# A change to a kernel

A Trainium2 kernel in raw Bass. Each change is traced through the code before it is run; then its result is given, and at the end why.

## The inputs

From the reference program:

~~~python
D_MODEL = 1024
BATCH = 1
SEQ = 256
DEPTH = 2
HEAD_DIM = 64
A_Q_HEADS = 8
A_KV_HEADS = 2
A_BLOCK = 128
WINDOW = 128
ROPE_THETA = 10000.0
B_HEADS = 8
GRID_W = 64
NA_MAX_KH = 8
NA_KW = 16
NA_QBLOCK_W = 16
NA_SPAN_W = 2 * NA_KW
A_Q_DIM = A_Q_HEADS * HEAD_DIM
A_KV_DIM = A_KV_HEADS * HEAD_DIM
B_DIM = B_HEADS * HEAD_DIM
ATTN_IN = A_Q_DIM + 2 * A_KV_DIM + 3 * B_DIM
ATTN_OUT = A_Q_DIM + B_DIM
SSM_D_INNER = 2 * D_MODEL
SSM_HEAD_DIM = 64
SSM_HEADS = SSM_D_INNER // SSM_HEAD_DIM
SSM_GROUPS = 8
SSM_STATE = 128
SSM_CONV = 5
SSM_CHUNK = 128
SSM_CONV_DIM = SSM_D_INNER + 2 * SSM_GROUPS * SSM_STATE
SSM_IN = SSM_D_INNER + SSM_CONV_DIM + 2 * SSM_HEADS
D_FF = 4 * D_MODEL
DN_ALPHA = (2 * DEPTH) ** 0.25
DN_BETA = (8 * DEPTH) ** -0.25
LN_EPS = 1e-5
RMS_EPS = 1e-5
NEG_INF = -1e30
N_ATTN_LAYERS = (DEPTH + 1) // 2
N_SSM_LAYERS = DEPTH // 2
EPS = 1e-6
BLOCK_Q = 128
RET_HEADS = 4
RET_DK = 64
RET_DV = 128
RET_CHUNK = 128
FOX_HEADS = 4
FOX_DH = 128
MLA_HEADS = 4
def setup_inputs(seed=0):
    out = dict(first_inputs(seed))
    for name, value in second_inputs(seed + 1).items():
        if name != "x":
            out[name + "_2"] = value
    return out
def setup_inputs(seed=0):
    import zlib
    import numpy as np
    out = dict(_drawn_inputs(seed))
    spreads = {}
    factors = {'attn_sink': 8.0,
     'attn_rpb': 5.934,
     'ssm_conv_b': 3.34,
     'ssm_D': 3.925,
     'mla_q_norm_g_2': 8.0,
     'mla_kv_norm_g_2': 5.379,
     'gate_b_2': 8.0,
     'router_grp_b_2': 5.941,
     'router_exp_b_2': 8.0}
    for name, (base, spread) in spreads.items():
        noise = np.random.default_rng([zlib.crc32(name.encode()), seed]).standard_normal(out[name].shape)
        drawn = base * np.exp(spread * noise) if base else spread * noise
        out[name] = __import__('jax').numpy.asarray(drawn.astype(out[name].dtype))
    for name, factor in factors.items():
        out[name] = (out[name] * factor).astype(out[name].dtype)
    return out
~~~

## The kernel

This version passes the check below. Parts that the changes do not touch are left out, as marked.

~~~python
from contextlib import ExitStack
import numpy as np
import concourse.bass as bass
from concourse import mybir
F32 = mybir.dt.float32
I32 = mybir.dt.int32
ALU = mybir.AluOpType
ACT = mybir.ActivationFunctionType
AX = mybir.AxisListType.X
P = 128
T = 256
D = 1024
# ... lines 13 to 26 left out
    def at(self, *key):
        if self.counting:
            return []
        return self.known[key]
class Counted:
    def then_inc(self, sem, n=1):
        return self
# ... lines 34 to 39 left out
class Engine:
# ... lines 41 to 43 left out
    def stage(self, name):
        self.sem = f"{self.name}_{name}"
    def wait_ge(self, *events):
        need = {}
        for ev in events:
            for sem, value in ev if isinstance(ev, list) else [ev] if ev else []:
                need[sem] = max(need.get(sem, 0), value)
        for sem, value in need.items():
            if self.past.get(sem, 0) < value:
                self.past[sem] = value
                self.e.wait_ge(self.sems[sem], value)
    def then_inc(self, ins, *keys):
        self.n[self.sem] = self.n.get(self.sem, 0) + 1
        ins.then_inc(self.sems[self.sem], 1)
        ev = (self.sem, self.n[self.sem])
        for key in keys:
            self.board.put(key if isinstance(key, tuple) else (key,), ev)
        return ev
# ... lines 62 to 68 left out
    def mm(self, o, lhsT, rhs, start, stop):
        return self.e.matmul(o, lhsT=lhsT, rhs=rhs, start=start, stop=stop, skip_group_check=True)
# ... lines 71 to 74 left out
    def ts(self, o, i, s1, s2, op0, op1=None):
# ... lines 76 to 80 left out
    def tt(self, o, a, b, op):
        return self.e.tensor_tensor(o, a, b, op)
    def cp(self, o, i):
        if self.name == "act":
            return self.e.copy(o, i)
        return self.e.tensor_copy(o, i)
# ... lines 87 to 90 left out
class Places:
# ... lines 92 to 98 left out
    def take(self, key, hold=False):
# ... lines 100 to 107 left out
    def drop(self, key):
        self.turn.append(self.home[key])
    def of(self, key):
        return self.bufs[self.home.get(key, 0)]
class Arena:
    def __init__(self, ap, size):
        self.ap, self.size, self.pos = ap, size, 0
    def get(self, *shape):
        n = 1
        for s in shape:
            n *= s
        a = self.ap[:, self.pos:self.pos + n]
        self.pos += n
        assert self.pos <= self.size, (self.pos, self.size)
        if len(shape) == 2:
            a = a.rearrange("p (a b) -> p a b", a=shape[0])
        if len(shape) == 3:
            a = a.rearrange("p (a b c) -> p a b c", a=shape[0], b=shape[1])
        return a
def build(nc, d, out, consts):
    with ExitStack() as ctx:
        board = Board()
        at = board.at
        def sb(name, shape, dt=F32):
            return ctx.enter_context(nc.sbuf_tensor(name, shape, dt))
        psb = [ctx.enter_context(nc.psum_tensor(f"ps{i}", [P, 512], F32))[:, :] for i in range(8)]
        banks = Places(psb)
# ... lines 135 to 137 left out
        XT = XTGB[:, 0:2048].rearrange("p (c t) -> p c t", c=8)
# ... lines 139 to 142 left out
        FIRST = ("maska", "ropec", "ropes")
# ... lines 144 to 147 left out
        ASZ = 32072
        TOP = ASZ - 3 * SLAB
        arena = Arena(sb("arena", [P, ASZ])[:, :], ASZ)
        arena.pos = ASZ - sum(consts[name] for name in FIRST)
        for name in FIRST:
            C[name] = arena.get(consts[name])
        BLOCK1 = ASZ - sum(consts[name] for name in FIRST)
# ... lines 155 to 159 left out
        for name in ("x0", "x1", "aq0", "aq1", "aq2", "aq3", "ident", "rope", "consts", "c", "pos", "gb", "sink", "maska", "ssmp", "late", "keep", "half0", "half1", "half2", "half3", "ada_b", "cols", "mod", "gate_b",
                     "fox_fb", "mla_g", "abias", "router_b", "rw", "srow", "se0", "se1", "se2", "out"):
            sems[name] = ctx.enter_context(nc.semaphore("s_" + name))
        for i in range(NRING + 6):
            sems[f"ring{i}"] = ctx.enter_context(nc.semaphore(f"s_ring{i}"))
        for e in ("pe", "act", "dve", "pool"):
            for st in STAGES:
                sems[f"{e}_{st}"] = ctx.enter_context(nc.semaphore(f"s_{e}_{st}"))
        for e in ("pe", "act", "pool"):
            for l in range(2):
                sems[f"{e}_gen{l}"] = ctx.enter_context(nc.semaphore(f"s_{e}_gen{l}"))
        for l in range(2):
            for j in range(3):
                sems[f"gen{l}_w{j}"] = ctx.enter_context(nc.semaphore(f"s_gen{l}_w{j}"))
            sems[f"gen{l}_x"] = ctx.enter_context(nc.semaphore(f"s_gen{l}_x"))
# ... lines 175 to 177 left out
        def load(sp, key, src, kc, n, hold=False):
            i, was = ring.take(key, hold)
            if was is not None:
                sp.wait_ge(at("free", was))
            shape[key] = (kc, n)
            sp.landed(sp.e.dma_start(ring.bufs[i][:, 0:kc * n], src), f"ring{i}", ("w", key))
        def slab(sp, key, name, off, kc, n, hold=False):
            load(sp, key, d[name][off:off + P * kc * n].rearrange("(p f) -> p f", p=P), kc, n, hold)
        def slabs_in_halves(sp, keys, name, offs, kc, n, by_chunk, sem):
            place = {}
            for h in range(2):
                for j, (key, off) in enumerate(zip(keys, offs)):
                    if h == 0:
                        place[key], was = ring.take(key)
                        if was is not None:
                            sp.wait_ge(at("free", was))
# ... lines 194 to 204 left out
        def load_behind_halves(sp, keys, name, offs, kc, n):
            place = {}
            for h in range(2):
                for key, off in zip(keys, offs):
# ... lines 209 to 212 left out
                    sp.wait_ge(at("free" if h else "free half", was))
# ... lines 214 to 216 left out
        def weights(key):
            kc, n = shape[key]
            return ring.of(key)[:, 0:kc * n].rearrange("p (c n) -> p c n", c=kc)
        def bank(pe, *key, hold=False):
            i, was = banks.take(key, hold)
            if was is not None:
                pe.wait_ge(at("read", *was))
            return psb[i]
        def ps_of(*key):
            return banks.of(key)
        def bcast(src):
            return src.partition_broadcast(P)
        def gemm_t1(pe, key, s, n, t, ready=None, kcs=8, xt=XT, mid=None):
            w = weights(s)
# ... lines 231 to 238 left out
            pe.then_inc(ins, (*key, t), *([("free", s)] if t else []))
# ... lines 240 to 242 left out
        def gemm_f(pe, key, s, nf, kcs=8, xt=XT, also=None, mid=None):
            w = weights(s)
            for f in range(0, nf, 2):
# ... lines 246 to 253 left out
                pe.then_inc(ins, (*key, f // 2), *([("free", s)] if f == nf - 2 else []))
# ... lines 255 to 265 left out
        def turned(e, key, t, dst, n, done):
            for c0 in range(0, n, 4):
                m = min(4, n - c0)
                e.wait_ge(at(*key, t, c0))
                ins = e.cp(dst[:, c0:c0 + m, t * P:(t + 1) * P],
                           ps_of(*key, t, c0)[:, 0:m * P].rearrange("p (a b) -> p a b", a=m))
                e.then_inc(ins, ("read", *key, t, c0), *([done] if c0 + m == n else []))
# ... lines 273 to 313 left out
        def norm_v(v, n, t, k):
# ... lines 315 to 322 left out
            return v.then_inc(v.ts(X[:, t, :], X[:, t, :], lmv[:, t, 0:1], lrs[:, t:t + 1], ALU.subtract, ALU.mult),
# ... lines 324 to 336 left out
        def rstd(pool, o, before, *done):
            pool.wait_ge(before, at("half"))
            return pool.then_inc(pool.tt(o, o, C["half"][:, 0:o.shape[-1]], ALU.pow), *done)
# ... lines 340 to 343 left out
        def rope(v, ps, nh, ctab, stab, outs, tmp, reads, done):
# ... lines 345 to 348 left out
            s1 = stab[:, 0:32].unsqueeze(1).to_broadcast([P, nh, 32])
            s2 = stab[:, 32:64].unsqueeze(1).to_broadcast([P, nh, 32])
            v.then_inc(v.tt(a, ps, cb, ALU.mult), *reads)
            v.then_inc(v.tt(b[:, :, 0:32], ps[:, :, 32:64], s1, ALU.mult), *reads)
            k = v.then_inc(v.tt(b[:, :, 32:64], ps[:, :, 0:32], s2, ALU.mult), *reads)
            v.wait_ge(k)
            for o in outs:
                k = v.then_inc(v.tt(o, a, b, ALU.add), *done)
# ... lines 357 to 360 left out
        def in_pool(pool):
# ... lines 362 to 372 left out
            pool.landed(pool.e.dma_start(posi, d["positions"]), "pos", "pos")
            next_gb(pool, "ln1_g", "ln1_b", 0, 0, "ln1")
            for i in range(3):
                for j, name in enumerate(("_g", "_b")):
                    pool.landed(pool.e.dma_start(lncol[:, i, j, :], d[("ln1", "ln2")[i % 2] + name][i // 2:i // 2 + 1, :]
                                                 .rearrange("a (q c) -> (a q) c", c=8)), "cols", "lncol")
            for l in range(2):
                for j, name in enumerate(("norm1_g", "norm2_g")):
# ... lines 381 to 392 left out
        def x_half_turned(e, t, c0):
            e.wait_ge(at("xt", 0, t, c0))
            ins = e.cp(XT[:, c0:c0 + 4, t * P:(t + 1) * P], ps_of("xt", 0, t, c0).rearrange("p (a b) -> p a b", a=4))
# ... lines 396 to 401 left out
        arena.pos = 0
        qT, kT = arena.get(4, T), arena.get(2, T)
        qbT, kbT = arena.get(4, T), arena.get(4, T)
        vA, vB = arena.get(2, P), arena.get(2, 512)
# ... lines 406 to 408 left out
        rot_tmp = arena.get(1024)
        a_s = [arena.get(512) for _ in range(4)]
        a_p = [arena.get(512) for _ in range(4)]
# ... lines 412 to 420 stand in the diff
            shape["aq"] = (8, 512)
            src = d["attn_w_in"][0:P * SLAB].rearrange("(p f) -> p f", p=P)
            for j in range(4):
                f = slice(j * 1024, (j + 1) * 1024)
                if j == 3:
                    sp.landed(sp.e.dma_start(X[:, 1, :], d["x"][P:T, :]), "x1", ("x0", 1))
                sp.landed(sp.e.dma_start(ring.bufs[i][:, f], src[:, f]), f"aq{j}", ("aq w", j))
            slab(sp, "akv", "attn_w_in", P * 4096, 8, 256)
            for j in range(3):
                slab(sp, f"ab{j}", "attn_w_in", P * (6144 + 4096 * j), 8, 512)
            sp.landed(sp.e.dma_start(abias, d["attn_bias"].rearrange("(p h f) -> p h f", p=P, h=8)), "abias", "abias")
            slab(sp, "ao0", "attn_w_out", 0, 4, 1024)
# ... lines 433 to 438 stand in the diff
        def attn_pe(pe):
            pe.stage("attn")
            w = weights("aq")
            for t in range(2):
# ... lines 443 to 447 left out
                    ins = pe.mm(ps, XT[:, c, t * P:(t + 1) * P], w[:, c, :], c == 0, c == 7)
                pe.then_inc(ins, ("aq", t), *([("free", "aq")] if t else []))
            gemm_t(pe, ("akv",), "akv", 256)
# ... lines 451 to 467 stand in the diff
                pe.wait_ge(at("w", "ao0"), *[at("aOT", c) for c in range(4)])
                for c in range(4):
                    ins = pe.mm(ps, OT[:, c, q // 2 * P:(q // 2 + 1) * P], w[:, c, q % 2 * 512:(q % 2 + 1) * 512],
                                c == 0, False)
                pe.then_inc(ins, ("ao a", q), *([("free", "ao0")] if q == 3 else []))
            def out_b(q, cs, before_2=None):
                w = weights("ao1")
                pe.wait_ge(at("w", "ao1"))
                t, n = q // 2, q % 2
                for c in cs:
                    if c == 2 and before_2:
                        before_2()
                    pe.wait_ge(at("aOT", 4 + c))
                    ins = pe.mm(ps_of("ao", q), OT[:, 4 + c, t * P:(t + 1) * P], w[:, c, n * 512:(n + 1) * 512],
                                False, c == 3)
                if cs[-1] == 3 and n == 1:
                    pe.then_inc(ins, ("ao", t), *([("free", "ao1")] if t else []))
            def scores(i):
                if i < 4:
                    qa, ka = qT[:, i, :], kT[:, i // 2, :]
# ... lines 488 to 494 stand in the diff
                        p0 = slice(64 * j, 64 * j + 64)
                        ins = pe.mm(ps[j][:, t * T:(t + 1) * T], qa[p0, t * P:(t + 1) * P], ka[p0, :], True, True)
                        if t:
                            pe.then_inc(ins, ("as", 2 * i + j))
            def turn_p(h):
                p_ = a_p[h % 4]
                ps = bank(pe, "at", h)
                pe.wait_ge(at("ap", h))
                for (t, kc, c0) in AB:
                    ins = pe.e.transpose(ps[:, kc * T + t * P:kc * T + (t + 1) * P], p_[:, c0:c0 + P], C["ident"])
# ... lines 505 to 511 stand in the diff
                        if i < 4:
                            va = vA[:, :, 64 * (h // 4):64 * (h // 4) + 64]
                        else:
                            va = vB[:, :, 64 * (h - 8):64 * (h - 8) + 64]
                        pe.wait_ge(at("apt", h))
                        ins = pe.mm(ps[64 * j:64 * j + 64, 0:T], va[:, kc, :], a_pt[h % 4][:, kc * T:(kc + 1) * T],
                                    kc == 0, kc == 1)
# ... lines 519 to 528 stand in the diff
                if i:
                    apply(i - 1)
# ... lines 531 to 539 stand in the diff
            out_b(3, (0, 1, 2, 3), lambda: turn_rows(pe, 1, 0, X, at("x", 1, 0)))
            for q in range(4):
                banks.drop(("ao", q))
        def attn_act(act):
            act.stage("attn")
            act.wait_ge(at("c"))
            act.then_inc(act.act(csil, small[:, 44:52], ACT.Silu), "csil")
            for t in range(2):
                act.wait_ge(at("akv", t), at("ak rope read", t))
# ... lines 549 to 562 stand in the diff
                if h >= 4:
                    act.wait_ge(at("at", h - 4))
                for t in range(2):
                    act.then_inc(act.act(p_[:, t * T:(t + 1) * T], s[:, t * T:(t + 1) * T], ACT.Exp,
# ... lines 567 to 570 left out
            def copy_pt(h):
# ... lines 572 to 574 left out
                act.then_inc(act.cp(a_pt[h % 4], ps_of("at", h)), ("apt", h), ("read", "at", h))
            def heads_out(i):
                act.wait_ge(at("av", i))
# ... lines 578 to 585 stand in the diff
                between(BETWEEN[i][0])
                if i:
                    heads_out(i - 1)
                between(BETWEEN[i][1])
# ... lines 590 to 594 left out
        def attn_dve(v):
# ... lines 596 to 600 left out
            k = None
            for t in range(2):
                v.wait_ge(at("aq", t), k)
# ... lines 604 to 609 stand in the diff
                k = rope(v, ps_of("akv", t)[:, 0:128].rearrange("p (h x) -> p h x", h=2), 2,
                         C["ropec"][:, t * 64:t * 64 + 64], C["ropes"][:, t * 64:t * 64 + 64],
                         [kv[:, :, 0, :], kv[:, :, 1, :]], rot_tmp, [("ak rope read", t)], [("ak rope", t)])
# ... lines 613 to 643 left out
                                    ALU.mult), ("ap", h))
            for i in range(AP):
                for h in (2 * i, 2 * i + 1):
# ... lines 647 to 652 stand in the diff
                k = add_rows(v, ("ao",), t)
                norm_v(v, 1, t, k)
                norm_turned(v, 1, t)
# ... lines 656 to 661 left out
        def ada_piece(v, l, s, acc):
            w = weights(("ada", l, s))
# ... lines 664 to 668 left out
            for c in range(1, 8):
                v.wait_ge(k)
                k = v.then_inc(v.stt(m_, w[:, c, :], csil[:, c:c + 1], m_, ALU.mult, ALU.add),
                               *([("ada", l, s), ("free", ("ada", l, s))] if c == 7 else []))
        def ada_dve(v, l, n, acc, ab):
            for s in PIECES[l][n]:
                ada_piece(v, l, s, acc)
            if n == 7:
                v.wait_ge(at("ada mm", l, 2), at("ada_b", l))
                for j in range(4):
                    o = slice(32 * j, 32 * j + 3)
                    v.then_inc(v.tt(modc[l][o, :], ps_of("ada", l)[o, :], ab[o, :], ALU.add), ("modc", l),
                               ("read", "ada", l))
        def ada_pe(pe, l, n, acc):
            for r in range(3):
                if n < 2 or 4 * r + 3 not in PIECES[l][n - 2]:
                    continue
                ps = bank(pe, "ada", l, hold=True) if r == 0 else ps_of("ada", l)
# ... lines 687 to 690 left out
                if r == 2:
                    banks.drop(("ada", l))
        def ada_b_pool(pool, l, ab):
            rows = d["ada_b"][12 * l:12 * l + 12, :].rearrange("(r j) n -> j r n", j=4)
            for j in range(4):
                pool.landed(pool.e.dma_start(ab[32 * j:32 * j + 3, :], rows[j]), "ada_b", ("ada_b", l))
# ... lines 697 to 701 left out
        def blocks_b(l, s):
            w = weights(("m2", l, s))
# ... lines 704 to 723 left out
        def mlp_pe(pe, l, n, hT, h0, acc, turn_0, sA, sB):
# ... lines 725 to 735 left out
            def plain(ps, q, start, mid=None):
                w = weights(("m2", l, NS))
# ... lines 738 to 745 left out
            for s in range(NS):
                a11, a12, a21, a22 = blocks_a(hT, s)
                b11, b12, b21, b22 = blocks_b(l, s)
                s1, s2, s3, s4_ = sA[s % 2]
                t1, t2, t3, t4 = sB
                pairs = {1: (a11, b11), 2: (a12, b21), 3: (s4_, b22), 4: (a22, t4), 5: (s1, t1), 6: (s2, t2), 7: (s3, t3)}
                last = s == NS - 1
                pe.wait_ge(at("w", ("m2", l, s)), at("h", l, s))
                for k in ORDER[last]:
                    ps = ps_of("P", l, k) if s else bank(pe, "P", l, k, hold=True)
                    a, b = pairs[k]
# ... lines 757 to 762 left out
                    pe.then_inc(ins, ("P done", l, s, k), *([("free", ("m2", l, s))] if k == 3 else []),
# ... lines 764 to 766 left out
            ps = bank(pe, "mo", l, hold=True)
            for k in ORDER[1]:
                banks.drop(("P", l, k))
            if l == 0:
                turn_0()
            pe.then_inc(plain(ps, 3, True, turn_0 if l else None), ("free", ("m2", l, NS)), ("mo", l))
            banks.drop(("mo", l))
        def mlp_act(act, l, hT, h0, sU):
# ... lines 775 to 790 left out
            act.then_inc(act.cp(sU, ps_of("P", l, 1)), ("P1", l), ("read", "P", l, 1))
        def block_sums(v, l, s, hT, sA, sB):
            a11, a12, a21, a22 = blocks_a(hT, s)
            b11, b12, b21, b22 = blocks_b(l, s)
            s1, s2, s3, s4_ = sA[s % 2]
# ... lines 796 to 799 left out
            if s >= 2:
                v.wait_ge(at("P done", l, s - 2, 6))
            k = v.then_inc(v.tt(s1, a21, a22, ALU.add), ("S", l, s))
            v.wait_ge(k)
            k = v.then_inc(v.tt(s2, s1, a11, ALU.subtract), ("S", l, s))
            v.then_inc(v.tt(s3, a11, a21, ALU.subtract), ("S", l, s))
            v.wait_ge(k)
            v.then_inc(v.tt(s4_, a12, s2, ALU.subtract), ("S", l, s))
            v.wait_ge(at("w", ("m2", l, s)), at("P done", l, s - 1, 5) if s else at("ada mm", l, 2))
            k1 = v.then_inc(v.tt(t1, b12, b11, ALU.subtract), ("T", l, s, 5))
            if s:
                v.wait_ge(at("P done", l, s - 1, 7))
            v.then_inc(v.tt(t3, b22, b12, ALU.subtract), ("T", l, s, 7))
            v.wait_ge(k1, at("P done", l, s - 1, 6) if s else None)
            k2 = v.then_inc(v.tt(t2, b22, t1, ALU.subtract), ("T", l, s, 6))
            v.wait_ge(k2, at("P done", l, s - 1, 4) if s else None)
            v.then_inc(v.tt(t4, b21, t2, ALU.subtract), ("T", l, s, 4), ("free", ("m2", l, s)))
# ... lines 817 to 843 left out
        def mlp_dve(v, l, hT, acc, ab, sA, sB):
            for s in range(8):
                if s == 7:
                    ada_dve(v, l, s, acc, ab)
# ... lines 848 to 852 left out
                if s < 7:
                    if l and s == 1:
                        gain_dve(v, 0)
                    ada_dve(v, l, s, acc, ab)
# ... lines 857 to 863 left out
        arena.pos = 0
        hT0 = arena.get(32, T)
        acc_at = arena.pos
        acc0 = [arena.get(512) for _ in range(8)]
        ab_at = arena.pos
        ab0, modc[0] = arena.get(512), arena.get(512)
        h0_at = arena.pos
# ... lines 871 to 918 left out
        arena.pos = 0
# ... lines 920 to 927 left out
        s_pos = arena.pos
        s_u = [arena.get(2, 260) for _ in range(2)]
        s_v = [arena.get(2, T) for _ in range(2)]
        s_tok = arena.get(2, 512)
        CONV = [2, 3, 0, 1] + list(range(4, 16))
        arena.pos = s_pos
        s_cb = [arena.get(768) for _ in range(2)]
        s_E = [arena.get(2, 768) for _ in range(3)]
        assert arena.pos <= BLOCK1
# ... lines 937 to 980 left out
        def z_chunk(pe, f):
# ... lines 982 to 987 left out
            pe.then_inc(ins, ("z", f), *([("free", s)] if f % 4 == 3 else []))
        def so_part(pe, s, q):
# ... lines 990 to 996 left out
            if q == 3:
                pe.then_inc(ins, ("free", ("so", s)), *([("so", 1)] if s == 3 else []))
            elif s == 3 and q == 1:
                pe.then_inc(ins, ("so", 0))
        def ssm_pe(pe):
# ... lines 1002 to 1052 left out
            def apply(i):
# ... lines 1054 to 1062 left out
                pe.then_inc(ins, ("sy", i), *([("free", "scan")] if i == SP - 1 else []))
# ... lines 1064 to 1091 left out
        def ssm_act(act):
            act.stage("ssm")
            act.wait_ge(at("u0"), at("ssmp"))
            for t in range(2):
                act.wait_ge(at("st", t))
                act.then_inc(act.cp(s_tok[:, t, :], ps_of("st", t)), "s tok", ("read", "st", t))
# ... lines 1098 to 1101 left out
            for n, i in enumerate(CONV):
# ... lines 1103 to 1107 left out
                k = act.then_inc(act.cp(u[:, :, 2:258], two(ps_of("sw", s, fp))), ("read", "sw", s, fp))
# ... lines 1109 to 1120 left out
                if n == 8:
                    act.wait_ge(at("arow mm"))
                    act.then_inc(act.cp(arow[0:32, :], ps_of("arow")[0:32, 0:T]), "arow", ("read", "arow"))
# ... lines 1124 to 1127 left out
            def z_out(f):
                act.wait_ge(at("z", f))
                return act.then_inc(act.cp(zT[:, f, :], ps_of("z", f)[:, 0:T]), ("read", "z", f))
# ... lines 1131 to 1166 left out
        def ssm_dve(v):
# ... lines 1168 to 1193 left out
            for n, i in enumerate(CONV):
# ... lines 1195 to 1202 left out
                if n == 8:
# ... lines 1204 to 1206 left out
                    k = v.then_inc(v.cp(bcol, ps[:, :, 1, :]), "cols", ("read", "acol"))
                    v.wait_ge(k, at("cols"), at("arow mm"))
                    v.then_inc(v.tt(scol, bcol, ncol, ALU.subtract), "scol")
# ... lines 1210 to 1240 left out
            def norm_a(g):
                z2, x2 = zT[:, 2 * g:2 * g + 2, :], xcT[:, 2 * g:2 * g + 2, :]
                v.wait_ge(at("y", 2 * g), at("y", 2 * g + 1), at("z silu", g // 2))
                v.then_inc(v.tt(z2, x2, z2, ALU.mult), ("yz", g))
# ... lines 1245 to 1275 left out
        arena.pos = 0
# ... lines 1277 to 1285 left out
        arena.pos = xbase + 12 * T
# ... lines 1287 to 1356 left out
        def mlp1_dve(v):
            v.stage("mlp1")
            v.wait_ge(at("XT", 3, 1), at("pos"), at("consts"))
            k = v.then_inc(v.cp(posf, posi))
# ... lines 1361 to 1367 left out
            k = v.then_inc(v.ts(rB, rB, MAGIC, None, ALU.subtract))
# ... lines 1369 to 1386 left out
            v.then_inc(v.cp(cv[:, :, 32:64], cv[:, :, 0:32]), "rope2")
# ... lines 1388 to 1394 left out
        arena.pos = xbase
# ... lines 1396 to 1408 left out
        arena.pos = after_misc
# ... lines 1410 to 1426 left out
        arena.pos = after_misc
# ... lines 1428 to 1434 left out
        arena.pos = keep
        m_bufs = att_bufs()
        arena.pos = max(att_end, arena.pos)
# ... lines 1438 to 1442 left out
        arena.pos = work
# ... lines 1444 to 1470 left out
        def x_sums(v, l, nn):
            v.wait_ge(at("XT", nn, 0), at("XT", nn, 1))
            k = v.then_inc(v.tt(bT[1], XT[:, 0:4, P:T], XT[:, 0:4, 0:P], ALU.subtract), ("bT", l))
            v.then_inc(v.tt(bT[3], XT[:, 4:8, P:T], XT[:, 0:4, P:T], ALU.subtract), ("bT", l))
            v.wait_ge(k)
            k = v.then_inc(v.tt(bT[2], XT[:, 4:8, P:T], bT[1], ALU.subtract), ("bT", l))
            v.wait_ge(k)
            v.then_inc(v.tt(bT[4], XT[:, 4:7, 0:P], bT[2][:, 0:3, :], ALU.subtract), ("bT", l))
            v.then_inc(v.tt(bT4, XT[:, 7, 0:P], bT[2][:, 3, :], ALU.subtract), ("bT", l))
        def slab_sums(v, l, k, part):
            w = weights(block_slab(l, k))
            S = bS[k % 2]
            if part == 0:
# ... lines 1484 to 1486 left out
                v.then_inc(v.tt(S[2], S[1], w[:, 0:4, 0:T], ALU.subtract), ("bS", l, k, 2))
            elif part == 1:
                v.wait_ge(at("bS", l, k, 1))
                v.then_inc(v.tt(w[:, 0:4, T:2 * T], w[:, 0:4, 0:T], w[:, 0:4, T:2 * T], ALU.subtract), ("bS", l, k, 3))
            else:
                v.wait_ge(at("bS", l, k, 2), at("bp", l, k - 1, 2) if k else None)
                v.then_inc(v.tt(bS4, w[:, 4:8, 0:T], S[2], ALU.subtract), ("bS", l, k, 4))
# ... lines 1494 to 1506 left out
        def slab_products(pe, l, k, r):
# ... lines 1508 to 1522 left out
            pe.then_inc(ins, ("bp", l, k, r), *([("free", slab_)] if r == 3 else []))
# ... lines 1524 to 1529 left out
        def slab_results(v, l, k, r):
            c11, c12, c21, c22 = block_parts(l, k)
            done = block_done(l, k)
            def plus(o, n, x):
                if BLOCKS[k][0] == "fq":
                    return v.stt(o, product(l, k, r, n), FS, x, ALU.mult, ALU.add)
                return v.tt(o, product(l, k, r, n), x, ALU.add)
            v.wait_ge(at("bp", l, k, r))
            if k < 2:
                if r == 1:
                    v.wait_ge(at("P1", l, k))
                    e = v.then_inc(plus(c12, 0, c11), ("U2", l, k), ("read", "bp", l, k, 1))
                    v.wait_ge(e)
                    v.then_inc(v.tt(c11, product(l, k, 0, 1), c11, ALU.add), done, ("read", "bp", l, k, 0))
                elif r == 2:
                    v.wait_ge(at("U2", l, k))
                    e = v.then_inc(plus(c21, 0, c12), ("U3", l, k), ("read", "bp", l, k, 2))
                    f = v.then_inc(v.tt(c12, product(l, k, 1, 1), c12, ALU.add), ("U4", l, k), ("read", "bp", l, k, 1))
                    v.wait_ge(e)
                    v.then_inc(v.tt(c22, product(l, k, 1, 1), c21, ALU.add), done, ("read", "bp", l, k, 1))
                    v.wait_ge(f)
                    v.then_inc(plus(c12, 1, c12), done, ("read", "bp", l, k, 2))
                else:
                    v.wait_ge(at("U3", l, k))
                    v.then_inc(plus(c21, 0, c21), done, ("read", "bp", l, k, 3))
                return
            if r == 0:
                v.wait_ge(at("P1", l, k))
                v.then_inc(plus(c12, 1, c11), ("U2", l, k), ("read", "bp", l, k, r))
            elif r == 1:
                v.wait_ge(at("U2", l, k))
                e = v.then_inc(plus(c21, 1, c12), ("read", "bp", l, k, r))
                v.then_inc(plus(c12, 0, c12), ("U4", l, k), ("read", "bp", l, k, r))
                v.wait_ge(e)
                v.then_inc(plus(c22, 0, c21), ("U3", l, k), ("read", "bp", l, k, r))
            elif r == 2:
                v.wait_ge(at("U3", l, k), at("U4", l, k))
                v.then_inc(plus(c12, 0, c12), done, ("read", "bp", l, k, r))
                v.then_inc(plus(c21, 1, c21), done, ("read", "bp", l, k, r))
            else:
                v.then_inc(plus(c11, 0, c11), done, ("read", "bp", l, k, r))
# ... lines 1571 to 1595 left out
        def causal_pe(pe, l, br, h, what, v_, bufs):
            sc, pr, pt, st = bufs
            k = (br, l)
            if what == "turn":
                ps = bank(pe, "ct", *k, h)
                pe.wait_ge(at("cp", *k, h))
# ... lines 1602 to 1610 left out
        def causal_act(act, l, br, h, what, bufs):
# ... lines 1612 to 1620 left out
            elif what == "turn":
# ... lines 1622 to 1625 left out
                act.then_inc(act.cp(pt[h % 2][:, 0:T], ps[:, 0:T]), ("cpt", *k, h), ("read", "ct", *k, h))
                act.then_inc(act.cp(pt[h % 2][:, T + P:], ps[:, T + P:]), ("cpt", *k, h), ("read", "ct", *k, h))
            elif h % 2 == 0:
                act.wait_ge(at("cv", *k, h))
                act.then_inc(act.cp(yT[br][:, h, :], ps_of("cv", *k, h)[:, 0:T]), ("yT", l, br), ("read", "cv", *k, h),
                                *([("free", ("attention", l))] if br == 2 else []))
        def causal_dve(v, l, br, h, what, bufs):
# ... lines 1633 to 1654 left out
            elif h % 2 == 1:
                v.wait_ge(at("cv", *k_, h))
                v.then_inc(v.cp(yT[br][:, h, :], ps_of("cv", *k_, h)[:, 0:T]), ("yT", l, br), ("read", "cv", *k_, h),
                              *([("free", ("attention", l))] if br == 2 else []))
        def mix_pe(pe, l, nn):
# ... lines 1660 to 1739 left out
            for t in range(2):
# ... lines 1741 to 1744 left out
                pe.then_inc(ins, ("qp", l, t), *([("free", ("wq", l))] if t else []))
# ... lines 1746 to 1754 left out
            for t in range(2):
# ... lines 1756 to 1758 left out
                pe.then_inc(ins, ("vm", l, t), *([("free", ("wkv", l))] if t else []))
# ... lines 1760 to 1794 left out
            def router(t, n):
# ... lines 1796 to 1799 left out
                if n:
                    pe.then_inc(ins, ("rt", l, t), *([("free", ("router", l))] if t else []))
                    banks.drop(("rt", l, t))
            def out(t, n, **between):
# ... lines 1804 to 1810 left out
                pe.then_inc(ins, ("ob", l, t, n), *([("free", ("ow", l, n))] if t else []))
# ... lines 1812 to 1826 left out
        def mix_act(act, l, nn):
# ... lines 1828 to 1839 left out
            act.then_inc(act.cp(misc[:, 0, :], ps_of("misc", l, 0)[:, 0:452]), ("misc ready", l), ("read", "misc", l, 0))
# ... lines 1841 to 1884 left out
            act.then_inc(act.cp(knT[:, 0:2, :], two(ps_of("kn", l, 0))), ("mla ready", l), ("read", "kn", l, 0))
            act.wait_ge(at("vm", l, 0))
            act.then_inc(act.cp(vM[:, 0, :], ps_of("vm", l, 0)), ("v", 2, l), ("read", "vm", l, 0))
# ... lines 1888 to 1911 left out
        def mix_dve(v, l, nn):
# ... lines 1913 to 1933 left out
            v.then_inc(v.cp(misc[:, 1, :], ps_of("misc", l, 1)[:, 0:452]), ("misc ready", l), ("read", "misc", l, 1))
# ... lines 1935 to 1994 left out
            lfk = v.then_inc(v.stt(lf, lf, 0.0, lt_, ALU.min, ALU.subtract))
# ... lines 1996 to 2035 left out
            for t in range(2):
                v.wait_ge(at("qp", l, t), k)
# ... lines 2038 to 2041 left out
                k = v.then_inc(v.ts(qpt[:, t, :], qpt[:, t, :], MS, None, ALU.mult), ("qp rope", l, t))
            v.wait_ge(at("kn", l, 2))
            v.then_inc(v.cp(knT[:, 2:4, :], two(ps_of("kn", l, 2))), ("mla ready", l), ("read", "kn", l, 2))
            v.wait_ge(at("vm", l, 1))
            v.then_inc(v.cp(vM[:, 1, :], ps_of("vm", l, 1)), ("v", 2, l), ("read", "vm", l, 1))
# ... lines 2047 to 2072 left out
            for br in range(3):
                for fp in range(4):
# ... lines 2075 to 2085 left out
                    v.then_inc(v.tt(m_, m_, t_, ALU.add), *([("mg", l, fp), ("free", ("extra", l))] if br == 2 else []))
# ... lines 2087 to 2130 left out
        arena.pos = xbase + 2 * SLAB
# ... lines 2132 to 2152 left out
        arena.pos = x_h_at
# ... lines 2154 to 2206 left out
        def general_act(act, l):
# ... lines 2208 to 2213 left out
            for e in range(NE):
                for fp in range(2):
# ... lines 2216 to 2221 left out
                    act.then_inc(act.cp(g_u, two(psb[2 * fp + 1])), ("gen silu", l, e, fp))
                act.wait_ge(at("gen w2 read", l, e))
                for t in range(2):
                    for n in range(2):
                        if e:
                            act.wait_ge(at("gen sum", l, e - 1, t))
                        act.then_inc(act.cp(g_y[:, t, n * 512:(n + 1) * 512], psb[4 + 2 * t + n]), ("gen y", l, e, t, n))
# ... lines 2229 to 2290 left out
        def moe_pool(pool, l, nn):
# ... lines 2292 to 2296 left out
            else:
                pool.wait_ge(at("free", last_over_gate[l]))
# ... lines 2299 to 2301 left out
        def moe_pe(pe, l, nn):
# ... lines 2303 to 2345 left out
            def inner(i, nm):
# ... lines 2347 to 2349 left out
                for c in range(8):
# ... lines 2351 to 2356 left out
                    if c == 3 and i == 0:
                        pe.then_inc(ins, ("free half", (nm, l, i, 0)), ("free half", (nm, l, i, 1)))
                pe.then_inc(ins, (nm, l, i), ("free", (nm, l, i, 0)), ("free", (nm, l, i, 1)))
# ... lines 2360 to 2365 left out
            def outer(i):
# ... lines 2367 to 2369 left out
                def part(f, n):
# ... lines 2371 to 2374 left out
                if i < NP - 1:
# ... lines 2376 to 2378 left out
                    pe.then_inc(ins, ("xy", l, i, 0), ("xy", l, i, 1), ("free", ("exp_w2", l, i, 0)),
                                ("free", ("exp_w2", l, i, 1)))
                else:
                    for n in range(2):
# ... lines 2383 to 2388 left out
                        pe.then_inc(ins, ("xy", l, i, n), *([("free", ("exp_w2", l, i, j)) for j in range(2)] if n else []))
# ... lines 2390 to 2472 left out
        def moe_act(act, l, nn):
# ... lines 2474 to 2483 left out
            def group_rows(g):
                for n in range(2):
# ... lines 2486 to 2488 left out
                    act.then_inc(act.cp(xr[:, n * 512:(n + 1) * 512], ps_of("xr", l, g, n)), ("xr ready", l, g, n),
# ... lines 2490 to 2494 left out
            for i in range(NP):
# ... lines 2496 to 2505 left out
                act.then_inc(act.cp(x_ht, ps_of("xht", l, i).rearrange("p (a b) -> p a b", a=4)),
# ... lines 2507 to 2518 left out
        def moe_dve(v, l, nn):
# ... lines 2520 to 2522 left out
            def best(x, n, many, mask, k, *done):
# ... lines 2524 to 2533 left out
                return v.then_inc(v.ts(mask, mask, many - 0.5, None, ALU.is_lt), *done)
# ... lines 2535 to 2551 left out
            def group_cols(g, name):
                v.wait_ge(at(name, l, g))
                k = {"gc": slice(0, 1), "gw": slice(1, 2), "gcw": slice(0, 2)}[name]
                v.then_inc(v.cp(cs[:, k, :], ps_of(name, l, g)[:, 0:16].rearrange("p (k e) -> p k e", k=2)[:, k, :]),
                           *([("gc in", l, g)] if name != "gw" else []), *([("gw in", l, g)] if name != "gc" else []),
                           ("read", name, l, g))
            def group_turned(g):
# ... lines 2559 to 2561 left out
                v.then_inc(v.cp(pgt, ps_of("pgt", l, g)[:, 0:T]), ("pgt ready", l, g), ("read", "pgt", l, g))
# ... lines 2563 to 2590 left out
            def weights_turned(i):
                v.wait_ge(at("pwt", l, i))
                if i in ptok:
                    if i == NP - 1:
                        v.wait_ge(at("xc", l, i - 2, 1))
                    v.then_inc(v.cp(ptok[i], ps_of("pw", l, i)[:, 0:T]), ("pwt ready", l, i), ("read", "pw", l, i))
# ... lines 2597 to 2795 left out
        def _(eng):
            sync_program(eng)
        @block.tensor
        def _(eng):
            tensor_program(eng)
        @block.scalar
        def _(eng):
            scalar_program(eng)
        @block.vector
        def _(eng):
            vector_program(eng)
        @block.gpsimd
        def _(eng):
# ... lines 2809 to 2934 left out
~~~

## The check

Each version is built for the chip and then run in the instruction-level simulator with its race detector on. The run must end, and the outputs must be finite and agree with the reference within bounds. A version can fail by a data race, a semaphore race, a deadlock, NaN or inf, wrong values, a read of memory that it has not written, or a refusal by the build. The simulator fills memory that was never written with NaN and refuses most reads of bytes that still belong to an earlier tile.

## Change 1, to the kernel above

~~~diff
--- before.py
+++ after.py
@@ -412,9 +412,87 @@
         a_pt = [arena.get(512) for _ in range(4)]
         a_st = [arena.get(16) for _ in range(4)]
         abias = arena.get(8, 512)
+        qX = [arena.get(4, P) for _ in range(4)]
+        qS = [[arena.get(4, T) for _ in range(2)] for _ in range(2)]
+        qS4 = arena.get(4, T)
+        assert arena.pos <= BLOCK1
         AH, AP = 16, 8
-        BETWEEN = [((0,), (4,)), ((1,), (5,)), ((8,), ()), ((9,), ()), ((2,), (6,)), ((3,), (7,)), ((10,), (11,)),
-                   ((12,), (13,))]
+        BETWEEN = [((0,), (1,)), ((2,), (3,)), ((4,), (5,)), ((6,), (7, 8)), ((9,), (10,)), ((12,), (11,)),
+                   ((13,), (14,)), ((15,), (16,))]
+        AB_GROUPS = ((1, 2), (6, 5), (7, 3), (4,))
+        def ab_x_sums(v):
+            x1, x2, x3, x4 = qX
+            v.wait_ge(at("XT", 0, 0), at("XT", 0, 1))
+            k = v.then_inc(v.tt(x1, XT[:, 0:4, P:T], XT[:, 0:4, 0:P], ALU.subtract), "qX")
+            v.then_inc(v.tt(x3, XT[:, 4:8, P:T], XT[:, 0:4, P:T], ALU.subtract), "qX")
+            v.wait_ge(k)
+            k = v.then_inc(v.tt(x2, XT[:, 4:8, P:T], x1, ALU.subtract), "qX")
+            v.wait_ge(k)
+            v.then_inc(v.tt(x4, XT[:, 4:8, 0:P], x2, ALU.subtract), "qX")
+        def ab_sums(e, k):
+            w = weights(f"ab{k}")
+            s1, s2 = qS[k % 2]
+            e.wait_ge(at("w", f"ab{k}"), at("qp", k - 2, 1) if k >= 2 else None)
+            i1 = e.then_inc(e.tt(s1, w[:, 0:4, T:2 * T], w[:, 4:8, T:2 * T], ALU.add), ("qS", k, 5))
+            e.wait_ge(i1)
+            i2 = e.then_inc(e.tt(s2, s1, w[:, 0:4, 0:T], ALU.subtract), ("qS", k, 6))
+            e.then_inc(e.tt(w[:, 0:4, T:2 * T], w[:, 0:4, 0:T], w[:, 0:4, T:2 * T], ALU.subtract), ("qS", k, 7))
+            e.wait_ge(i2, at("qp", k - 1, 2) if k else None)
+            e.then_inc(e.tt(qS4, w[:, 4:8, 0:T], s2, ALU.subtract), ("qS", k, 3))
+        def ab_product(k, r, n):
+            ps = ps_of("qp", k, r)[:, n * T:(n + 1) * T]
+            return ps if k == 2 else ps.rearrange("p (f t) -> p f t", f=2)
+        def ab_parts(k):
+            if k == 2:
+                return vB[:, 0, 0:T], vB[:, 1, 0:T], vB[:, 0, T:2 * T], vB[:, 1, T:2 * T]
+            g = (qbT, kbT)[k]
+            return g[:, 0:2, 0:P], g[:, 0:2, P:T], g[:, 2:4, 0:P], g[:, 2:4, P:T]
+        def ab_products(pe, k, r):
+            w = weights(f"ab{k}")
+            s1, s2 = qS[k % 2]
+            x1, x2, x3, x4 = qX
+            pairs = {1: (XT[:, 0:4, 0:P], w[:, 0:4, 0:T]), 2: (XT[:, 4:8, 0:P], w[:, 4:8, 0:T]), 3: (XT[:, 4:8, P:T], qS4),
+                     4: (x4, w[:, 4:8, T:2 * T]), 5: (x1, s1), 6: (x2, s2), 7: (x3, w[:, 0:4, T:2 * T])}
+            ps = bank(pe, "qp", k, r, hold=r == 0)
+            pe.wait_ge(at("w", f"ab{k}"), at("qX"))
+            for n, p in enumerate(AB_GROUPS[r]):
+                x, y = pairs[p]
+                if p in (3, 5, 6, 7):
+                    pe.wait_ge(at("qS", k, p))
+                for f in range(1 if k == 2 else 2):
+                    for c in range(4):
+                        if k == 2:
+                            ins = pe.mm(ps[:, n * T:(n + 1) * T], x[:, c, :], y[:, c, :], c == 0, c == 3)
+                        else:
+                            ins = pe.mm(ps[:, n * T + f * P:n * T + (f + 1) * P], y[:, c, f * P:(f + 1) * P], x[:, c, :],
+                                        c == 0, c == 3)
+            pe.then_inc(ins, ("qp", k, r), *([("free", f"ab{k}")] if r == 3 else []))
+            if r == 1:
+                banks.drop(("qp", k, 0))
+        def ab_first(act, k):
+            act.wait_ge(at("qp", k, 0))
+            act.then_inc(act.cp(ab_parts(k)[0], ab_product(k, 0, 0)), ("qP1", k), ("read", "qp", k, 0))
+        def ab_results(v, k, r):
+            c11, c12, c21, c22 = ab_parts(k)
+            def plus(o, q, n, x, *done):
+                return v.then_inc(v.tt(o, ab_product(k, q, n), x, ALU.add), ("read", "qp", k, q), *done)
+            v.wait_ge(at("qp", k, r))
+            if r == 1:
+                v.wait_ge(at("qP1", k))
+                e = plus(c12, 1, 0, c11, ("qU2", k))
+                v.wait_ge(e)
+                plus(c11, 0, 1, c11, ("qlow", k))
+            elif r == 2:
+                v.wait_ge(at("qU2", k))
+                e = plus(c21, 2, 0, c12, ("qU3", k))
+                f = plus(c12, 1, 1, c12)
+                v.wait_ge(e)
+                plus(c22, 1, 1, c21, ("qhigh", k))
+                v.wait_ge(f)
+                plus(c12, 2, 1, c12, ("qlow", k))
+            else:
+                v.wait_ge(at("qU3", k))
+                plus(c21, 3, 0, c21, ("qhigh", k))
         AB = [(t, kc, t * T + kc * P) for kc in range(2) for t in range(2)]
         def attn_sp(sp):
             i, _ = ring.take("aq")
@@ -433,6 +511,8 @@
             slab(sp, "ao1", "attn_w_out", P * SLAB, 4, 1024)
         def attn_pool(pool):
             pool.stage("attn")
+            for k in range(3):
+                ab_sums(pool, k)
             for t in range(2):
                 rstd(pool, lrs[:, t:t + 1], at("var", 1, t), ("rstd", 1, t))
             next_gb(pool, "ln2_g", "ln2_b", 0, 0, "ln2", at("x gb", 1, 1))
@@ -451,17 +531,6 @@
             for t in range(2):
                 turn(pe, ("aqT",), t, lambda c: qtok[:, t, c * P:(c + 1) * P], 4, at("aq rope", t))
                 turn(pe, ("akT",), t, lambda c: kdup[:, t, c * P:(c + 1) * P], 2, at("ak rope", t))
-            def proj(j):
-                s = f"ab{j // 4}"
-                w = weights(s)
-                ps = bank(pe, "ab", j)
-                pe.wait_ge(at("w", s))
-                for c in range(8):
-                    if j < 8:
-                        ins = pe.mm(ps[:, 0:T], w[:, c, (j % 4) * P:(j % 4 + 1) * P], XT[:, c, :], c == 0, c == 7)
-                    else:
-                        ins = pe.mm(ps, XT[:, c, (j - 8) * P:(j - 7) * P], w[:, c, :], c == 0, c == 7)
-                pe.then_inc(ins, ("ab", j), *([("free", s)] if j in (3, 7, 9) else []))
             def out_a(q):
                 w = weights("ao0")
                 ps = bank(pe, "ao", q, hold=True)
@@ -488,7 +557,8 @@
                     pe.wait_ge(at("aqT"), at("akT"))
                 else:
                     qa, ka = qbT[:, i - 4, :], kbT[:, i - 4, :]
-                    pe.wait_ge(at("abT", i - 4), at("abT", i))
+                    part = "qlow" if i < 6 else "qhigh"
+                    pe.wait_ge(at(part, 0), at(part, 1))
                 ps = [bank(pe, "as", 2 * i + j) for j in range(2)]
                 for t in range(2):
                     for j in range(2):
@@ -505,7 +575,7 @@
                 pe.then_inc(ins, ("at", h))
             def apply(i):
                 ps = bank(pe, "av", i)
-                pe.wait_ge(at("avA" if i < 4 else "avB"))
+                pe.wait_ge(at("avA") if i < 4 else at("qlow" if i < 6 else "qhigh", 2))
                 for kc in range(2):
                     for j in range(2):
                         h = 2 * i + j
@@ -519,10 +589,12 @@
                 pe.then_inc(ins, ("av", i))
             def between(what):
                 for j in what:
-                    if j < 10:
-                        proj(j)
+                    if j < 12:
+                        ab_products(pe, j // 4, j % 4)
+                    elif j < 16:
+                        out_a(j - 12)
                     else:
-                        out_a(j - 10)
+                        out_b(0, (0, 1))
             for i in range(AP):
                 scores(i)
                 between(BETWEEN[i][0])
@@ -531,9 +603,10 @@
                 between(BETWEEN[i][1])
                 turn_p(2 * i)
                 turn_p(2 * i + 1)
-            out_b(0, (0, 1, 2))
+            out_b(0, (2,))
+            out_b(1, (0, 1))
             apply(AP - 1)
-            out_b(1, (0, 1, 2))
+            out_b(1, (2,))
             out_b(0, (3,))
             out_b(1, (3,))
             out_b(2, (0, 1, 2, 3))
@@ -549,14 +622,6 @@
                 act.then_inc(act.cp(vA[:, t, :], ps_of("akv", t)[:, 128:256]), "avA", ("read", "akv", t))
             for t in range(2):
                 turned(act, ("aqT",), t, qT, 4, ("aqT",))
-            def proj(j):
-                ps = ps_of("ab", j)
-                act.wait_ge(at("ab", j))
-                if j < 8:
-                    ins = act.cp((qbT if j < 4 else kbT)[:, j % 4, :], ps[:, 0:T])
-                    act.then_inc(ins, ("abT", j), ("read", "ab", j))
-                else:
-                    act.then_inc(act.cp(vB[:, j - 8, :], ps), "avB", ("read", "ab", j))
             def exps(h):
                 s, p_, sm = a_s[h % 4], a_p[h % 4], a_st[h % 4]
                 act.wait_ge(at("amax", h))
@@ -578,8 +643,8 @@
                 act.then_inc(act.cp(OT[:, i, :], ps_of("av", i)[:, 0:T]), ("aOT", i), ("read", "av", i))
             def between(what):
                 for j in what:
-                    if j < 10:
-                        proj(j)
+                    if j < 12 and j % 4 == 0:
+                        ab_first(act, j // 4)
             for i in range(AP):
                 exps(2 * i)
                 exps(2 * i + 1)
@@ -604,6 +669,8 @@
                 k = rope(v, ps_of("aq", t).rearrange("p (h x) -> p h x", h=8), 8, C["ropec"][:, t * 64:t * 64 + 64],
                          C["ropes"][:, t * 64:t * 64 + 64], [qtok[:, t, :].rearrange("p (h x) -> p h x", h=8)],
                          rot_tmp, [("read", "aq", t)], [("aq rope", t)])
+                if t == 0:
+                    ab_x_sums(v)
             for t in range(2):
                 kv = kdup[:, t, :].rearrange("p (g c x) -> p g c x", g=2, c=2)
                 v.wait_ge(at("akv", t), k)
@@ -647,6 +714,9 @@
                     scores(h)
                 for h in (2 * i, 2 * i + 1):
                     normalise(h)
+                for j in BETWEEN[i][0] + BETWEEN[i][1]:
+                    if j < 12 and j % 4:
+                        ab_results(v, j // 4, j % 4)
             v.wait_ge(at("consts"))
             ada_piece(v, 0, 0, acc0)
             for t in range(2):
~~~

### Trace

1. The diff in order, without judgement.
 - Arena: adds `qX` (4 × 512), `qS` (4 × 1024) and `qS4` (1024), then an assert against `BLOCK1`.
 - `BETWEEN` is redistributed. `AB_GROUPS` and the `ab_*` helpers are added, covering `XT`, the ring slabs `ab0..2`, banks `("qp",k,r)`, `qbT`, `kbT` and `vB`.
 - Pool: three `ab_sums` before its `rstd`.
 - PE: `proj` is removed, `scores` and `apply` wait on `qlow`/`qhigh`, and `between` runs `out_a` as items 12 to 15 and gains item 16. `out_b` is split.
 - Activation: `proj` goes and `ab_first` comes.
 - Vector: `ab_x_sums` after the first rope, `ab_results` after each pair's `normalise`.

2. Algebra. With w11, w12 = `w[:,0:4,0:T]`, `w[:,0:4,T:2T]` and w21, w22 the lower chunks, the Pool forms s1=w12+w22, s2=s1-w11, s3=w11-w12, s4=w21-s2. The Vector forms x1=x21-x11, x3=x22-x21, x2=x22-x1, x4=x12-x2. Products are P1=w11x11, P2=w21x12, P3=s4x22, P4=w22x4, P5=s1x1, P6=s2x2, P7=s3x3. This is Winograd's form for the transposed product, with P4 added because x4 has the flipped sign. `ab_results` gives c11=P1+P2, c12=P1+P6+P5+P3, c21=P1+P6+P7+P4, c22=P1+P6+P7+P5. Expected sums match.

3. Placement. For k<2, c12 is `g[:,0:2,P:T]`: low features, second tokens. For k=2 it is `vB[:,1,0:T]`, again second tokens and low columns. Both agree with the operand order in `ab_products`, where k=2 makes x stationary. Each result holds 256 values a partition, as does each half bank.

4. Are slab bytes overwritten while needed? s3 replaces w12 after `e.wait_ge(i1)`, so s1 has read it. No product uses raw w12. P1, P2, P4 and s4 use other bytes. `free` comes at r=3, after PE waited for `qS` 3 and 7, so a refill follows the Pool's last access.

5. Are the sum buffers reused too early? k=2 reuses `qS[0]`, guarded by `at("qp", 0, 1)`, the group (6,5) that reads both. `qS4` is rewritten after `at("qp", k-1, 2)`, the group (7,3). `qX` is written once and all four writes are under the `qX` key. Closed.

6. In-place results on Vector. r=1: U2 reads c11, then `v.wait_ge(e)`, then c11 is rewritten. r=2: U3 reads c12, and U4, which itself reads the same c12, rewrites it in place next, with no wait between. c22 waits for e, and the last c12 for f. r=3 rewrites c21, whose producer was waited for. Raw reads after writes all have waits, which the Trainium skill's VectorE page requires even on one engine.

7. PSUM flags. Each product half, and each f quarter, runs c=0..3 completely before the next `start`. The Trainium skill's PSUM page says a first matmul clears bits, not data, over the whole bank; finished quarters are not accumulated again, so nothing is lost. In group 0 Activation reads P1 and Vector reads P2 of the same bank: `v.wait_ge(at("qP1", k))` comes before the Vector reads P2, so the two reads are ordered. The Vector waits for the whole group's event before reading beside PE.

8. Bank rotation by hand, on the reading that a non-hold take goes to the tail and a drop appends (`take` itself is left out). Numbering banks from as0, after the turns: i=0 as0=b0, as1=b1, qp00=b2 held, qp01=b3, at0=b4, at1=b5. i=1: as2=b6, as3=b7, qp02=b0, av0=b1, qp03=b3. The last waits for every read of qp01, including P5 at r=2. Can that read come? `ab_results(0,2)` needs qp02, already issued, and `normalise(2)`, `normalise(3)`, whose scores are issued. It comes.

9. Middle trip i=3: as6=b4, as7=b5, qp12=b6, av2=b0, qp13=b1 (was qp11, read at Vector r=2 of this trip), qp20=b7 held (was qp10, read in trip 2). i=4: as8=b4, as9=b5, qp21=b6 (was qp12), drop b7, av3=b0, qp22=b1 (was qp13). The earlier reads of as6, as7, qp12 and qp13 are in Vector's trip 3, and that of av2 is in Activation's trip 3.

10. Last trips. i=5: `out_a(0)` holds b6 (was qp21, read through trip 4), av4=b7 (was qp20), qp23=b0 (was av3). i=6: ao1=b5, av5=b7, ao2=b0 (was qp23, read in trip 5). i=7: ao3=b7, av6=b1, at14=b3, at15=b2, av7=b4. Four held and four moving banks suffice. `out_b(0,(0,1))` needs aOT 4 and 5, copied by Activation in trips 5 and 6.

11. Consumers. `scores(4)` waits `qlow` 0 and 1, whose r=1 and r=2 events lie in trips 0 to 3. `scores(6)` waits `qhigh`, complete in trip 3. `apply(4)` and `apply(5)` use vB columns 0..255 (`qlow` 2, complete in trip 4); `apply(6)` and `apply(7)` use the high half, complete in trip 5.

12. Could Pool block? `ab_sums(2)` waits for qp 0,1 and 1,2. PE issues those by i=3 and needs only `qS` 0 and 1 before. The printed `rstd` that follows serves norm 1, after attention. Operands are all SBUF, which GPSIMD may use. The ring: ao0 is needed before ab2 is freed, but it is taken right after ab2, so with any ring of two or more slots it does not wait for ab2.

13. `ab_x_sums` waits for both XT halves. `aq` 1 needs the second half, and nothing in Vector's t loop produces it after the sums, so no circular wait. `k` is local there.

14. Space: printed items plus likely sizes for lines 406-408 give about 19776 + 7168 = 26944 elements, under `BLOCK1`, near 31300 if the mask takes 512. The new part passes `TOP` = 19784 if `SLAB` is 4096. Does a transfer land there during attention? The `FIRST` tables lie in that top region and attention uses them, and the key `("free", "scan")` suggests later use of the region. The lines which load it are left out, as are possible hidden uses of `abT`, `avB` or `("ab", j)`. The printed lines show no conflict.

15. Weighing: no certain fault appears. The riskiest new access is the in-place s3 write to the slab under PE's reads, closed by separate columns and `pe.wait_ge(at("qS", k, p))`. The bank reuse at qp03 closes as well. The residue is the unseen use of the arena top. The forecast is a pass.

Verdict before the run: it passes the check (chance of passing: 77 in 100).

### Result

The version deadlocked.

~~~text
DeadlockException: Deadlock detected!
simulate(): machine quiescent with 37 timeline(s) still parked — deadlock:
  core 0 I-1122: parked on SemWait { wait: SyncWait { sync_type: semaphore, id: 156, ant_name: Some("s_act_attn"), wait_mode: sem_ge_imm, wait_value: Some(15), wait_reg: None }, receive_overhead_ns: 29 }
  core 0 I-13402: parked on SemWait { wait: SyncWait { sync_type: semaphore, id: 150, ant_name: Some("s_pe_mix0"), wait_mode: sem_ge_imm, wait_value: Some(73), wait_reg: None }, receive_overhead_ns: 8 }
[cut]
~~~

## Trying a fix

The cut message shows I-1122 waiting for `s_act_attn` 15 and I-13402 for `s_pe_mix0` 73, a PE count of a later stage. Change 1 records `("qp", k, r)` in `ab_products`, but `mix_pe` already records `("qp", l, t)`. `board.put` files both under one key, and `wait_ge` takes every pair listed. So `at("qp", 0, 0)` in `ab_first` also asks for the mix count. Activation stops inside attention, PE likely starves at `s_act_attn` 15, and mix never starts. `at("qp", 0, 1)` and `at("qp", 1, 1)` on Vector, and the Pool's `at("qp", 0, 1)`, have the same slip; `ps_of` and `read` of those keys likely mix banks too. A repair must give attention keys of their own. Renaming the new group everywhere leaves the mix stage, with its left-out users, untouched.

~~~diff
--- before.py
+++ after.py
@@ -433,13 +433,13 @@
             w = weights(f"ab{k}")
             s1, s2 = qS[k % 2]
-            e.wait_ge(at("w", f"ab{k}"), at("qp", k - 2, 1) if k >= 2 else None)
+            e.wait_ge(at("w", f"ab{k}"), at("abp", k - 2, 1) if k >= 2 else None)
             i1 = e.then_inc(e.tt(s1, w[:, 0:4, T:2 * T], w[:, 4:8, T:2 * T], ALU.add), ("qS", k, 5))
             e.wait_ge(i1)
             i2 = e.then_inc(e.tt(s2, s1, w[:, 0:4, 0:T], ALU.subtract), ("qS", k, 6))
             e.then_inc(e.tt(w[:, 0:4, T:2 * T], w[:, 0:4, 0:T], w[:, 0:4, T:2 * T], ALU.subtract), ("qS", k, 7))
-            e.wait_ge(i2, at("qp", k - 1, 2) if k else None)
+            e.wait_ge(i2, at("abp", k - 1, 2) if k else None)
             e.then_inc(e.tt(qS4, w[:, 4:8, 0:T], s2, ALU.subtract), ("qS", k, 3))
         def ab_product(k, r, n):
-            ps = ps_of("qp", k, r)[:, n * T:(n + 1) * T]
+            ps = ps_of("abp", k, r)[:, n * T:(n + 1) * T]
             return ps if k == 2 else ps.rearrange("p (f t) -> p f t", f=2)
         def ab_parts(k):
@@ -454,5 +454,5 @@
             pairs = {1: (XT[:, 0:4, 0:P], w[:, 0:4, 0:T]), 2: (XT[:, 4:8, 0:P], w[:, 4:8, 0:T]), 3: (XT[:, 4:8, P:T], qS4),
                      4: (x4, w[:, 4:8, T:2 * T]), 5: (x1, s1), 6: (x2, s2), 7: (x3, w[:, 0:4, T:2 * T])}
-            ps = bank(pe, "qp", k, r, hold=r == 0)
+            ps = bank(pe, "abp", k, r, hold=r == 0)
             pe.wait_ge(at("w", f"ab{k}"), at("qX"))
             for n, p in enumerate(AB_GROUPS[r]):
@@ -467,15 +467,15 @@
                             ins = pe.mm(ps[:, n * T + f * P:n * T + (f + 1) * P], y[:, c, f * P:(f + 1) * P], x[:, c, :],
                                         c == 0, c == 3)
-            pe.then_inc(ins, ("qp", k, r), *([("free", f"ab{k}")] if r == 3 else []))
+            pe.then_inc(ins, ("abp", k, r), *([("free", f"ab{k}")] if r == 3 else []))
             if r == 1:
-                banks.drop(("qp", k, 0))
+                banks.drop(("abp", k, 0))
         def ab_first(act, k):
-            act.wait_ge(at("qp", k, 0))
-            act.then_inc(act.cp(ab_parts(k)[0], ab_product(k, 0, 0)), ("qP1", k), ("read", "qp", k, 0))
+            act.wait_ge(at("abp", k, 0))
+            act.then_inc(act.cp(ab_parts(k)[0], ab_product(k, 0, 0)), ("qP1", k), ("read", "abp", k, 0))
         def ab_results(v, k, r):
             c11, c12, c21, c22 = ab_parts(k)
             def plus(o, q, n, x, *done):
-                return v.then_inc(v.tt(o, ab_product(k, q, n), x, ALU.add), ("read", "qp", k, q), *done)
-            v.wait_ge(at("qp", k, r))
+                return v.then_inc(v.tt(o, ab_product(k, q, n), x, ALU.add), ("read", "abp", k, q), *done)
+            v.wait_ge(at("abp", k, r))
             if r == 1:
                 v.wait_ge(at("qP1", k))
~~~

With `abp` used for events, reads and banks, attention waits only for attention's own counts, and the mix key `("qp", l, t)` regains its single meaning. The printed bank rotation and the product order close without a cycle. The rename adds no space and no increments. What remains is a left-out key that is also called `abp`, a clash of the other new names, or a race or wrong value that the early deadlock hid. These weigh less than the clear collision. Chance of passing: 82 in 100.

The patched version passed the check.

The run confirms that the shared key was the fault and that no second one stops the check; the patched version was not run on a chip. It does not show which engines the two ids name. How `board.put` stores a key was inferred, since its body is left out. The patch cures the fault and gives up nothing of the change. The forecast's "only for attention's own counts" is too narrow: `at("w", f"ab{k}")` and `at("XT", 0, 0)` lie outside them. The printed lines show no other name to mend.

## Why change 1 failed

The rule that decides is that a wait on a board key asks for every event filed under that key in the whole program, so none of those events may depend on the wait. It comes from the kernel's code: `wait_ge` walks lists of events, `"qX"` is put four times for one wait, and `at` returns an empty list while `counting` and `self.known[key]` otherwise, which fits a first pass that gathers the events of all stages. Before the change the projections used `("ab", j)`, which no other printed stage records, so in the printed code `at("ab", j)` holds only attention events.

A chip would hang too, since the program itself contains these waits; the Trainium skill's page on debugging hangs lists unsatisfiable semaphore waits as a cause.

The trace in hindsight. The place not visited is the namespace of the new keys. Step 8 traced the banks and step 12 settled the Pool with "PE issues those by i=3", both assuming that `at("qp", k, r)` holds only events of `ab_products`. Step 12's answer is false: of the two `qp` keys that `ab_sums(2)` waits for, `at("qp", 0, 1)` also carries a mix-stage event, while `("qp", 1, 2)` is not shared. The guard in step 5 is that same wait: it does keep `qS[0]` from being reused too early, as step 5 says, but it cannot be met during attention.

Steps 8 and 9 also treated read events and bank homes under `("qp", k, r)` as belonging to attention alone; the mix stage's bank takes and reads for its own `qp` results stand in left-out lines, so whether those were shared as well is not shown. Step 8's "It comes" is false, because `ab_results(v, 0, 1)` parks the Vector queue before the r=2 reads, and step 15's "The bank reuse at qp03 closes as well" falls with it. Step 11's `qlow` and `qhigh` events, placed in trips 0 to 5, are never reached for the same reason, and neither are the Vector reads that steps 9 and 10 place in the later trips. Step 15's weighing fails too: the residue was not the unseen use of the arena top but a name that the printed lines already used. Step 14 asked about hidden uses of the old names but did not search for the new ones, then said that the printed lines show no conflict.

The printed code showed it: `mix_pe` has `pe.then_inc(ins, ("qp", l, t), ...)` and `mix_dve` has `v.wait_ge(at("qp", l, t), k)`. With both indices able to be 0 or 1, comparing key tuples finds four shared keys. The patched version, which changes nothing but this name, passes with the same bank rotation, Pool order and in-place slab writes.

To carry over. When a change adds keys to a shared board of events or banks, search the whole kernel for each new name and compare the tuples by length and index range. Where a key accumulates events, a collision can make an early wait depend on a later stage, and the program deadlocks if that stage depends on the wait.
